# A change to a kernel

A Trainium2 kernel in raw Bass. Each change is traced through the code before it is run; then its result is given, and at the end why.

## The inputs

From the reference program:

~~~python
D_MODEL = 1024
BATCH = 1
SEQ = 512
DEPTH = 2
N_A_LAYERS = DEPTH // 2
N_B_LAYERS = DEPTH - N_A_LAYERS
HEAD_DIM = 64
ROPE_DIMS = HEAD_DIM // 4
ROPE_THETA = 500000.0
NORM_EPS = 1e-5
Q_BLOCK = 128
DIFF_HEADS = 6
DIFF_V_DIM = 2 * HEAD_DIM
DIFF_QK_WIDTH = DIFF_HEADS * 2 * HEAD_DIM
DIFF_V_WIDTH = DIFF_HEADS * DIFF_V_DIM
MEM_TOKENS = 256
MEM_HEADS = 4
MEM_Q_WIDTH = MEM_HEADS * HEAD_DIM
DIL_GROUPS = ((128, 1), (512, 4), (2048, 16))
DIL_HEADS = 12
DIL_BLOCK = 128
DIL_QK_WIDTH = len(DIL_GROUPS) * DIL_HEADS * HEAD_DIM
A_IN_WIDTH = 2 * DIFF_QK_WIDTH + DIFF_V_WIDTH + MEM_Q_WIDTH
B_IN_WIDTH = DIL_QK_WIDTH + MEM_Q_WIDTH
MIX_OUT_WIDTH = DIFF_V_WIDTH + MEM_Q_WIDTH
PEER_HEADS = 8
PEER_N_KEYS = 128
PEER_N_EXPERTS = PEER_N_KEYS ** 2
PEER_TOPK = 16
PEER_QUERY_DIM = 256
PEER_HALF = PEER_QUERY_DIM // 2
PEER_CHUNK = 128
kernel_name = "hybrid_diffattn_dilated_peer_yoco"
_drawn_inputs = setup_inputs
def setup_inputs(seed: int = 0) -> dict:
    key = jax.random.key(seed)
    ks = jax.random.split(key, 18)
    f32 = jnp.float32
    def nrm(k, shape, scale):
        return jax.random.normal(k, shape, f32) * scale
    def gain(k, shape):
        return 1.0 + 0.02 * jax.random.normal(k, shape, f32)
    D = D_MODEL
    return {
        "x": nrm(ks[0], (BATCH, SEQ, D), 1.0),
        "mem": nrm(ks[1], (BATCH, MEM_TOKENS, D), 1.0),
        "norm_mix": gain(ks[2], (DEPTH, D)),
        "a_w_in": nrm(ks[3], (N_A_LAYERS, D, A_IN_WIDTH), D ** -0.5),
        "a_lambda": nrm(ks[4], (N_A_LAYERS, 4, HEAD_DIM), 0.1),
        "a_subln": gain(ks[5], (N_A_LAYERS, DIFF_V_DIM)),
        "b_w_in": nrm(ks[6], (N_B_LAYERS, D, B_IN_WIDTH), D ** -0.5),
        "norm_mem": gain(ks[7], (DEPTH, D)),
        "w_mem_kv": nrm(ks[8], (DEPTH, D, 2 * MEM_Q_WIDTH), D ** -0.5),
        "w_out": nrm(ks[9], (DEPTH, MIX_OUT_WIDTH, D), MIX_OUT_WIDTH ** -0.5),
        "norm_ffn": gain(ks[10], (DEPTH, D)),
        "peer_wq": nrm(ks[11], (DEPTH, D, PEER_HEADS * PEER_QUERY_DIM), D ** -0.5),
        "peer_keys": nrm(ks[12], (DEPTH, PEER_HEADS, 2, PEER_N_KEYS, PEER_HALF), PEER_HALF ** -0.5),
        "peer_u": nrm(ks[13], (DEPTH, PEER_N_EXPERTS, D), D ** -0.5),
        "peer_v": nrm(ks[14], (DEPTH, PEER_N_EXPERTS, D), PEER_TOPK ** -0.5),
        "shared_norm": gain(ks[15], (D,)),
        "shared_w_kv": nrm(ks[16], (D, 2 * DIL_QK_WIDTH), D ** -0.5),
        "final_norm": gain(ks[17], (D,)),
    }
def setup_inputs(seed=0):
    import zlib
    import numpy as np
    out = dict(_drawn_inputs(seed))
    spreads = {}
    factors = {'a_lambda': 3.219,
     'norm_mem': 7.605,
     'shared_norm': 7.251,
     'final_norm': 8.28,
     'a_subln': 2.968,
     'norm_ffn': 2.975}
    for name, (base, spread) in spreads.items():
        noise = np.random.default_rng([zlib.crc32(name.encode()), seed]).standard_normal(out[name].shape)
        drawn = base * np.exp(spread * noise) if base else spread * noise
        out[name] = jnp.asarray(drawn.astype(out[name].dtype))
    for name, factor in factors.items():
        out[name] = (out[name] * factor).astype(out[name].dtype)
    return out
~~~

## The kernel

This version passes the check below. Parts that the changes do not touch are left out, as marked.

~~~python
import itertools
import math
from contextlib import ExitStack
import numpy as np
import concourse.bass as bass
from concourse import mybir
F32 = mybir.dt.float32
F32R = mybir.dt.float32r
BF16 = mybir.dt.bfloat16
F16 = mybir.dt.float16
U32 = mybir.dt.uint32
ALU = mybir.AluOpType
# ... lines 13 to 17 left out
S = 512
M = 256
HD = 64
KC = D // P
TT = S // P
# ... lines 23 to 27 left out
MEM_HEADS = 4
# ... lines 29 to 69 left out
class Program:
    def __init__(self):
        self.sync = self.gpsimd = self.tensor = self.scalar = self.vector = None
    def keep(self, engine):
        def decorate(f):
            if engine == "sync":
                self.sync = f
            elif engine == "gpsimd":
                self.gpsimd = f
            elif engine == "tensor":
                self.tensor = f
            elif engine == "scalar":
# ... lines 82 to 108 left out
def value_stage(nc, name, before, w_dram, gain, n_chunks, cw, h, n_near, out, raw, next_w):
    tiles = TT
    block = Program()
    st = Stage(nc, name)
    with st.ctx:
# ... lines 114 to 116 left out
        bank = st.ps("bank", [P, 4, 512])
# ... lines 118 to 145 left out
        def product(pe, c, t):
            n = c * tiles + t
            if n < 4:
                pe.wait_ge(before.x_added, 3 + n)
                pe.wait_ge(before.x_lo_ready, 2 * (t + 1))
            else:
                pe.wait_ge(moved, n - 3)
            for k in range(KC):
                if t == 0:
                    pe.wait_ge(lo_ready, c * KC + k + 1)
                if t == 0 and c == n_near:
                    pe.wait_ge(spread, 2 * (k + 1))
                for s, (a, b) in enumerate(((0, hi(c)), (0, lo(c)), (1, hi(c)))):
                    mm = pe.matmul(bank[:, n % 4, 0:cw], (h if c < n_near else far_h)[a][:, k, t * P:(t + 1) * P],
                                   b[:, k, :], start=(k == 0 and s == 0), stop=(k == KC - 1 and s == 2))
            mm.then_inc(summed, 1)
# ... lines 162 to 192 left out
        def _(pe):
            for c in range(n_chunks):
                for t in range(tiles):
                    if c or t:
                        product(pe, c, t)
# ... lines 198 to 207 left out
    block.sems, block.load_first, block.upper, block.lower = st.sems, load_first, upper, lower
    block.first_product = lambda pe: product(pe, 0, 0)
    return block
def dilated_stage(nc, name, ident, ident_b, masks, h, w_dram, gain, rope, v, mem, mem_dram, o, mix_dram, raw, next_w, merge):
# ... lines 212 to 216 left out
    EARLY = 2
    UP = DIL
    DIL_END = EARLY + UP * PAIRS
    UNITS = DIL_END + EARLY
# ... lines 221 to 226 left out
    both, near, peak, below, share, total = merge
# ... lines 228 to 236 left out
    block = Program()
    st = Stage(nc, name)
    with st.ctx:
# ... lines 240 to 252 left out
        bank = st.ps("bank", [P, 2, 512])
# ... lines 254 to 259 left out
        (hi_ready, lo_ready, summed, bank_free, shuffled, sin_ready, rot_done, scored, maxed, biased, exped, turned,
         t_moved, valued, copied, returned, inverted, o_moved, near_stored, near_loaded, shifted, cexped, combined, own,
         mem_k_loaded, mem_v_loaded) = [
            st.sem(s) for s in ("hi_ready", "lo_ready", "summed", "bank_free", "shuffled", "sin_ready", "rot_done",
                                "scored", "maxed", "biased", "exped", "turned", "t_moved", "valued", "copied",
                                "returned", "inverted", "o_moved", "near_stored", "near_loaded", "shifted", "cexped", "combined", "own",
# ... lines 266 to 275 left out
        def _(sp):
            def load(m):
                sp.dma_start(w[:, m % 2, :, :], w_dram[m]).then_inc(w_loaded[m % 2], 16)
            def store_near(i):
                sp.wait_ge(o_moved, EARLY + UP * (i + 1))
# ... lines 281 to 307 left out
        def _(pe, follow):
            def product(K):
                m, k = K // KC, K % KC
                pe.wait_ge(lo_ready, K + 1)
                if k == 0 and m >= 2:
                    pe.wait_ge(bank_free, m - 1)
                for s, (a, b) in enumerate(((w_hi, h_hi), (w_lo, h_hi), (w_hi, h_lo))):
                    mm = pe.matmul(bank[:, m % 2, :], a[:, m % 2, k, :], b[:, k, :],
                                   start=(k == 0 and s == 0), stop=(k == KC - 1 and s == 2))
                if k == KC - 1:
                    mm.then_inc(summed, 1)
            def scores(n):
# ... lines 320 to 323 left out
                elif n and is_dil(last):
                    pe.wait_ge(maxed, last + 1)
                elif n:
# ... lines 327 to 373 left out
            def turn_back(n):
                pe.wait_ge(copied, n + 1)
                if n:
                    pe.wait_ge(o_moved, n)
# ... lines 378 to 389 left out
            for K in range(LEAD * KC):
                product(K)
            for s in range(UNITS + 3):
                for K in range(first_step(s), first_step(s + 1)):
                    product(K)
                if DENSE < s < UNITS:
                    scores(s)
                if 0 <= s - 2 < UNITS:
# ... lines 398 to 400 left out
                if 0 <= s - 3 < UNITS - 1:
                    turn_back(s - 3)
                if 0 <= s - 1 < UNITS:
                    turn(s - 1)
                if s >= UNITS - 1:
                    if s - UNITS + 1 < TURNED:
                        follow.turn_o(pe, s - UNITS + 1)
        @block.keep("scalar")
        def _(act, follow):
# ... lines 410 to 446 left out
            for s in range(UNITS + 3):
                if DENSE + 1 < s and s - 1 < UNITS:
                    exps(s - 1)
                if 0 <= s - 3 < UNITS:
                    copy_output(s - 3)
                if 0 <= s - 2 < UNITS:
                    move_turned(s - 2)
                if s in (UNITS, UNITS + 1):
                    follow.upper_w(act, s - UNITS)
                    follow.upper_o(act, s - UNITS)
                if 0 <= s - 1 < UNITS and s <= DENSE + 1:
# ... lines 458 to 466 left out
        def _(dve, follow):
# ... lines 468 to 486 left out
            def rotate(m):
# ... lines 488 to 495 left out
                dve.tensor_tensor(to, crossed, straight, ALU.add).then_inc(rot_done, 1)
            def maximum(n):
# ... lines 498 to 502 left out
                if is_dil(n):
                    dve.wait_ge(turned, n - 1)
                    for hh in range(2):
                        for a in range(2):
                            ins = dve.tensor_tensor_reduce(
                                e[:, n % 2, hh, a, :], score_banks(n)[:, hh, a, :],
                                masks[:, min(place(n)[1], 1), a * HALF:(a + 1) * HALF], 1.0, LOWEST, ALU.add, ALU.max,
# ... lines 510 to 516 left out
            def finish(n):
                dve.wait_ge(returned, n + 1)
                if n:
                    dve.wait_ge(o_moved, n)
# ... lines 521 to 528 left out
                dve.tensor_tensor(to, o_ps[:, 0:2, :].rearrange("p a (h c) -> p a h c", c=HD),
                                  rec[:, :, :].unsqueeze(3).broadcast_to([P, 2, 2, HD]),
                                  ALU.mult).then_inc(o_moved, 1)
            def shift(i):
                far = both[:, i % 2, 1, :, :, :]
                dve.wait_ge(near_loaded, 16 * (i + 1))
                dve.wait_ge(o_moved, EARLY + UP * (i + 1))
# ... lines 536 to 539 left out
            def combine(i):
# ... lines 541 to 544 left out
                step(dve.tensor_tensor(total[:, :, :], share[:, 0, :, :], share[:, 1, :, :], ALU.add))
# ... lines 546 to 552 left out
                dve.tensor_tensor(o[:, :, 2 * i * HD:2 * (i + 1) * HD].rearrange("p r (h c) -> p r h c", c=HD),
                                  near[:, :, :, 0:HD], far[:, :, :, 0:HD], ALU.add).then_inc(combined, 1)
# ... lines 555 to 569 left out
            for s in range(UNITS + 4):
                if s in (UNITS + 2, UNITS + 3):
                    follow.lower_w(dve, s - UNITS - 2)
                    follow.lower_o(dve, s - UNITS - 2)
                if s == DENSE:
                    halves(TILES - 1)
                if 0 <= s - 1 < UNITS:
                    maximum(s - 1)
                if 0 <= s - 4 < UNITS:
                    finish(s - 4)
                for K in range(first_step(s), first_step(s + 1)):
                    rope_turn(K)
                    if K + KC < KSTEPS:
                        lower(K + KC)
                if s == DENSE:
                    sines(TILES - 1)
                    rotate(TILES - 1)
                if s >= 9 and (s - 9) % UP == 0 and (s - 9) // UP < PAIRS - 2:
                    shift((s - 9) // UP)
                if s >= 10 and (s - 10) % UP == 0 and (s - 10) // UP < PAIRS - 2:
                    combine((s - 10) // UP)
                if s == LATE:
                    shift(PAIRS - 2)
                if s == LATE + 1:
                    combine(PAIRS - 2)
            dve.wait_ge(combined, PAIRS - 1)
            dve.wait_ge(o_moved, UNITS)
        def turn_last(pe):
            pe.wait_ge(copied, UNITS)
            pe.wait_ge(o_moved, UNITS - 1)
            for a in range(2):
                mm = pe.transpose(o_ps[:, a, :], oT[:, a, :], ident[:, :])
            mm.then_inc(returned, 1)
    def o_ready(pe, f):
        if f < PAIRS - 1:
            pe.wait_ge(combined, f + 1)
        elif f >= PAIRS:
            pe.wait_ge(o_moved, EARLY if f == PAIRS else UNITS)
    block.sems, block.o_ready, block.next_loaded, block.late = st.sems, o_ready, next_loaded, turn_last
    block.near_stored, block.near_free = (near_stored, 16 * PAIRS), (combined, PAIRS - 1)
    return block
def front_stage(nc, a, consts, x, gains, rstd, h, mem0, mem_dram, raw, next_w, split, warm):
    PIECE = KC * P
    PIECES = 8
    RP = NR
    RW = 6
    AHEAD_F = 3
    EARLY_F = 3
    x_hi, x_lo = h
    ident, loads, narrowed, lam_rows, neg_lam = consts
    def piece_source(q):
        layer, kind, half = 1 - q // 4, q // 2 % 2, q % 2
        if kind == 0:
            return a[f"w_mem_k{layer}"][half]
        return a[f"w_mem_v{layer}"][0][:, half * (KC // 2):(half + 1) * (KC // 2), :]
    def by_vector(q):
        return q % 4 < 2
    with Stage(nc, "front") as st:
        memx = st.sb("memx", [P, MT, D])
        junk = st.sb("junk", [P, 2, D])
        ssq = st.sb("ssq", [P, MT + TT])
        mrstd = st.sb("mrstd", [P, MT])
        diag = st.sb("diag", [P, MT + TT, P])
        mem = [[st.sb(f"mem{layer}_{n}", [P, KC, M], F32R) for n in range(2)] for layer in range(2)]
        w = [st.sb(f"w{n}", [P, RW, PIECE], F32R) for n in range(2)]
        mem1 = st.sb("mem1", [P, 2, MT, M])
        dots = st.sb("dots", [P, 2])
        t_ps = st.ps("t_ps", [P, 4, 512])
        bank = st.ps("bank", [P, 4, 512])
        mem_loaded = [st.sem(f"mem_loaded{t}") for t in range(MT)]
        x_loaded = [st.sem(f"x_loaded{t}") for t in range(TT)]
        next_loaded = [st.sem(f"next_loaded{n}") for n in range(AHEAD)]
# ... lines 642 to 659 left out
        with nc.Block() as block:
# ... lines 661 to 697 left out
            def _(pe):
# ... lines 699 to 707 left out
                def turn_x(f):
                    if f == 0:
                        pe.wait_ge(mem_lo_ready[0], KC)
                        pe.wait_ge(mem_lo_ready[1], KC)
                    if f >= 4:
                        pe.wait_ge(x_lo_ready, f - 3)
                    for t in range(TT):
                        if f == 0:
                            pe.wait_ge(diag_ready, MT + t + 1)
                        mm = pe.matmul(t_ps[:, f % 4, t * P:(t + 1) * P], x[:, t, f * P:(f + 1) * P],
                                       diag[:, MT + t, :], start=True, stop=True)
                    mm.then_inc(x_turned, 1)
# ... lines 720 to 748 left out
                for layer, turn in enumerate((turn_mem, turn_x)):
# ... lines 750 to 828 left out
            def _(dve):
# ... lines 830 to 837 left out
                def square(t):
# ... lines 839 to 841 left out
                    dve.tensor_tensor_reduce(junk[:, 0, :], x[:, t, :], x[:, t, :], 1.0, 0.0, ALU.mult, ALU.add,
# ... lines 843 to 854 left out
                dve.tensor_tensor_reduce(junk[:, 0, :], memx[:, 0, :], memx[:, 0, :], 1.0, 0.0, ALU.mult, ALU.add,
                                         ssq[:, 0:1]).then_inc(mem_squared, 1)
                dve.wait_ge(mem_squared, MT)
                dve.tensor_scalar(ssq[:, 0:MT], ssq[:, 0:MT], 1.0 / D, EPS, ALU.mult, ALU.add).then_inc(mem_meaned, 1)
# ... lines 859 to 880 left out
                dve.tensor_scalar(ssq[:, MT:MT + TT], ssq[:, MT:MT + TT], 1.0 / D, EPS, ALU.mult,
                                  ALU.add).then_inc(x_meaned, 1)
# ... lines 883 to 900 left out
                for n in range(2):
                    dve.tensor_tensor_reduce(junk[:, 0, 0:HD], lam_rows[:, 2 * n * HD:(2 * n + 1) * HD],
                                             lam_rows[:, (2 * n + 1) * HD:(2 * n + 2) * HD], 1.0, 0.0,
                                             ALU.mult, ALU.add, dots[:, n:n + 1]).then_inc(dotted, 1)
# ... lines 905 to 915 left out
                step(dve.tensor_scalar(neg_lam, neg_lam, -LAMBDA_INIT, None, ALU.add))
# ... lines 917 to 921 left out
def first_mix_stage(nc, name, ident, ident_b, causal, h, w_feat, w_tok, rope, mem, o, neg_lam, subln, raw, next_w, ss, split, warm):
    NA = DIFF_HEADS
# ... lines 924 to 939 left out
    UNITS = [("mem", u) for u in range(MEM_HEADS)] + [("diff", hd, t) for hd in range(NA) for t in range(TT)]
    NUNITS = len(UNITS)
    last_unit = {hd: max(n for n, u in enumerate(UNITS) if u[:2] == ("diff", hd)) for hd in range(NA)}
# ... lines 943 to 946 left out
    ENDING = NUNITS - 1
    def first_step(s):
        return LEAD * KC + sum(QUOTA[:s])
    def is_diff(n):
        return UNITS[n][0] == "diff"
    def blocks(n):
        return UNITS[n][2] + 1 if is_diff(n) else 8
    def mem_place(n):
        u = UNITS[n][1]
# ... lines 956 to 960 left out
    block = Program()
    st = Stage(nc, name)
    with st.ctx:
# ... lines 964 to 974 left out
        stat = st.sb("stat", [P, NUNITS, 3, 4])
        junk = st.sb("junk", [P, P])
        bank = st.ps("bank", [P, 2, 512])
# ... lines 978 to 982 left out
        (v_loaded, hi_ready, lo_ready, summed, bank_free, shuffled, sin_ready, rot_done, scored, maxed, biased, exped,
         mixed, turned, t_moved, valued, inverted, o_moved, squared, meaned, rooted, normed, own) = [st.sem(s) for s in (
             "v_loaded", "hi_ready", "lo_ready", "summed", "bank_free", "shuffled", "sin_ready", "rot_done", "scored",
             "maxed", "biased", "exped", "mixed", "turned", "t_moved", "valued", "inverted", "o_moved", "squared",
# ... lines 987 to 1019 left out
        def _(pe, follow):
            def product(K):
                i, k = K // KC, K % KC
                what = ITEMS[i]
                if k == 0 and i >= 2:
                    pe.wait_ge(bank_free, i - 1)
                if what[0] == "v":
                    c, t = what[1:]
                    if t == 0 and k % 2 == 0:
                        pe.wait_ge(lo_ready, first_piece[f"v{c}"] + k // 2 + 1)
                    at = slice(t * P, (t + 1) * P)
                    for s, (a, b) in enumerate(((h_hi, wv_hi), (h_hi, wv_lo), (h_lo, wv_hi))):
                        mm = pe.matmul(bank[:, i % 2, 0:CW], a[:, k, at], b[:, k, :],
                                       start=(k == 0 and s == 0), stop=(k == KC - 1 and s == 2))
                else:
                    q = TILE_ITEMS.index(i)
                    if q >= AHEAD and k % (KC // 2) == 0:
                        pe.wait_ge(lo_ready, first_piece[q] + k // (KC // 2) + 1)
                    for s, (a, b) in enumerate(((w_hi, h_hi), (w_lo, h_hi), (w_hi, h_lo))):
                        mm = pe.matmul(bank[:, i % 2, :], a[:, q % 2, k, :], b[:, k, :],
                                       start=(k == 0 and s == 0), stop=(k == KC - 1 and s == 2))
                if k == KC - 1:
                    mm.then_inc(summed, 1)
            def scores(n):
# ... lines 1044 to 1046 left out
                elif n:
                    pe.wait_ge(exped, n - 1 if n > LAST else n)
                if is_diff(n):
                    _, hd, t = UNITS[n]
# ... lines 1051 to 1087 left out
            def output(n):
                pe.wait_ge(t_moved, n + 1)
                if n >= 2:
                    pe.wait_ge(o_moved, n - 1)
                if is_diff(n):
                    _, hd, t = UNITS[n]
# ... lines 1094 to 1108 left out
            for K in range(LEAD * KC):
                product(K)
            for s in range(NUNITS + 3):
                if s <= LAST:
                    for K in range(first_step(s), first_step(s + 1)):
                        product(K)
                if LAST < s < NUNITS:
                    scores(s)
                if s > ENDING:
                    if s - 2 < NUNITS:
                        turn(s - 2)
                    follow.turn_o(pe, s - ENDING - 1)
                if 0 <= s - 3 < NUNITS:
# ... lines 1122 to 1124 left out
                if 0 <= s - 2 < NUNITS and s <= ENDING:
# ... lines 1126 to 1129 left out
        def _(act, follow):
# ... lines 1131 to 1174 left out
            for s in range(NUNITS + 3):
                if ENDING <= s and s - 1 < NUNITS:
                    exps(s - 1)
                if 0 <= s - 3 < NUNITS:
                    move_turned(s - 3)
                if 0 <= s - 1 < NUNITS and s < ENDING:
                    exps(s - 1)
                if s == NUNITS + 1:
# ... lines 1183 to 1197 left out
        def _(dve, follow):
# ... lines 1199 to 1211 left out
            def denominators(n):
# ... lines 1213 to 1221 left out
                dve.scalar_tensor_tensor(out=e[:, n % 3, 0, 0:width], in0=e[:, n % 3, 1, 0:width],
                                         scalar=stat[:, n, 0, 2:3], in1=e[:, n % 3, 0, 0:width],
                                         op0=ALU.mult, op1=ALU.add).then_inc(mixed, 1)
            def finish(n):
                dve.wait_ge(valued, n + 1)
                dve.wait_ge(inverted, n + 1)
                if is_diff(n):
                    _, hd, t = UNITS[n]
                    to = o[:, t, hd * P:(hd + 1) * P]
                    dve.tensor_scalar(to, o_ps[:, n % 2, 0:P], stat[:, n, 0, 0:1], None, ALU.mult).then_inc(o_moved, 1)
                    dve.wait_ge(o_moved, n + 1)
                    dve.tensor_tensor_reduce(junk[:, :], to, to, 1.0, 0.0, ALU.mult, ALU.add,
                                             ss[:, hd, t:t + 1]).then_inc(squared, 1)
                else:
# ... lines 1236 to 1240 left out
                    dve.tensor_tensor(to, fr, by, ALU.mult).then_inc(o_moved, 1)
            def mean():
                at = slice(0, EARLY_HEADS)
                dve.wait_ge(squared, TT * EARLY_HEADS)
                dve.tensor_scalar(ss[:, at, :], ss[:, at, :], 1.0 / P, EPS, ALU.mult, ALU.add).then_inc(meaned, 1)
# ... lines 1246 to 1267 left out
            def rotate(i):
# ... lines 1269 to 1273 left out
                dve.tensor_tensor(kq[:, hd % 2, 0 if what == "q" else 1, :], tsin[:, :], tcos[:, :],
                                  ALU.add).then_inc(rot_done, 1)
# ... lines 1276 to 1293 left out
            def after_item(K):
# ... lines 1295 to 1307 left out
                elif K % KC == 0:
# ... lines 1309 to 1311 left out
            for s in range(NUNITS + 4):
                if 0 <= s - 1 < NUNITS:
                    maximum(s - 1)
                if s == NUNITS + 2:
                    follow.lower_o(dve, 0)
                if LAST <= s - 2 < NUNITS:
                    denominators(s - 2)
                if 0 <= s - 4 < NUNITS:
                    finish(s - 4)
                if s <= LAST:
                    for K in range(first_step(s), first_step(s + 1)):
                        after_item(K)
                if 0 <= s - 1 < LAST:
                    denominators(s - 1)
                if s == LAST:
                    follow.lower_w(dve, 0)
                    for K in range(KSTEPS, KSTEPS + KC):
                        after_item(K)
                if s == 0:
                    step(dve.tensor_scalar(subln[:, 1:2], subln[:, 0:1], 1.0 - LAMBDA_INIT, None, ALU.mult))
                if s == NUNITS + 1:
                    follow.lower_w(dve, 1)
                if s == MEAN:
                    mean()
                if s == MEAN + 3:
                    normalise()
            dve.wait_ge(normed, 1)
            dve.wait_ge(squared, TT * NA)
    def o_ready(pe, f):
        if f < EARLY_HEADS:
            pe.wait_ge(normed, 1)
        elif f >= NA:
            pe.wait_ge(o_moved, UNITS.index(("mem", MEM_HEADS - 1)) + 1)
    block.sems, block.o_ready, block.next_loaded = st.sems, o_ready, next_loaded
    block.late = lambda pe: None
    return block
def out_stage(nc, name, mixing, rows, ident, w_dram, q_dram, o, strided, o_gain, x_gain, x, rstd, h, ring, ss, merge, mix_dram, warm):
    HALF = D // 2
    BANKS = 4
    STRIDED_TO = DIL_HEADS * HD // P
    o_ahead = O_AHEAD[strided]
    HEADS_LEFT = range(DIFF_HEADS - 3, DIFF_HEADS)
    LEFT = slice(HEADS_LEFT[0], HEADS_LEFT[-1] + 1)
    PAIR = DIL_HEADS // 2 - 1
    W = HD + 2
    h_hi, h_lo = h
    raw, hi, lo = ring
    block = Program()
    st = Stage(nc, name)
    with st.ctx:
        w_hi = st.sb("w_hi", [P, KC, D], F32R)
        w_lo = st.sb("w_lo", [P, KC, D], F32R)
        junk = st.sb("junk", [P, 2, HALF])
        ssq = st.sb("ssq", [P, TT, 2])
        diag = st.sb("diag", [P, TT, P])
        t_ps = st.ps("t_ps", [P, BANKS, 512])
        bank = st.ps("bank", [P, 2, 2, 512])
        loaded = [st.sem(f"loaded{r}") for r in range(NR)]
        (w_hi_ready, w_lo_ready, o_turned, o_hi_ready, o_lo_ready, q_hi_ready, q_lo_ready, summed, added,
         squared, halved, meaned, rooted, inverted, diag_ready, x_turned, x_hi_ready, x_lo_ready, own, completed) = [
            st.sem(s) for s in (
                "w_hi_ready", "w_lo_ready", "o_turned", "o_hi_ready", "o_lo_ready", "q_hi_ready",
                "q_lo_ready", "summed", "added", "squared", "halved", "meaned", "rooted", "inverted", "diag_ready",
                "x_turned", "x_hi_ready", "x_lo_ready", "own", "completed")]
        head_meaned, head_rooted, near_loaded, shifted, cexped = [st.sem(s) for s in (
            "head_meaned", "head_rooted", "near_loaded", "shifted", "cexped")]
        def loads(n):
            return n // NR
# ... lines 1380 to 1393 left out
        def turn_o(pe, k):
            if k >= BANKS:
                pe.wait_ge(o_lo_ready, k - BANKS + 1)
            left = KC - 1 if strided else KC - len(HEADS_LEFT)
            if k >= left:
                pe.wait_ge(completed, k - left + 1)
            else:
                mixing.o_ready(pe, rows[k])
            at = slice(rows[k] * P, (rows[k] + 1) * P)
            for t in range(TT):
                mm = pe.transpose(o_place(k, t), o[:, t, at], ident[:, :])
            mm.then_inc(o_turned, 1)
        def upper_w(act, k):
            if k >= NR:
                act.wait_ge(loaded[k % NR], 16 * loads(k))
            else:
                act.wait_ge(mixing.next_loaded[k], 16)
# ... lines 1411 to 1416 left out
        def lower_w(dve, k):
            dve.wait_ge(w_hi_ready, k + 1)
            dve.tensor_tensor(w_lo[:, rows[k], :], raw[:, k % NR, :], w_hi[:, rows[k], :].bitcast(F32),
                              ALU.subtract).then_inc(w_lo_ready, 1)
        def lower_o(dve, k):
            f = rows[k]
            dve.wait_ge(o_hi_ready, k + 1)
            dve.scalar_tensor_tensor(out=o_columns(h_lo, f), in0=o_bank(k),
                                     scalar=1.0 if o_gain(f) is None else o_gain(f),
                                     in1=o_columns(h_hi, f).bitcast(F32), op0=ALU.mult,
                                     op1=ALU.subtract).then_inc(o_lo_ready, 1)
        @block.keep("sync")
        def _(sp):
            if strided:
                sp.wait_ge(*mixing.near_stored)
                sp.wait_ge(*mixing.near_free)
                sp.dma_start(merge[1][:, :, :, :].rearrange("p r h c -> p r (h c)"),
                             mix_dram[PAIR].rearrange("(j r) c -> j r c", r=DIL)).then_inc(near_loaded, 16)
            for n in range(NR, KC + NR):
                sp.wait_ge(w_lo_ready, n - NR + 1)
                sp.dma_start(raw[:, n % NR, :], w_dram[rows[n]] if n < KC else q_dram[n - KC])\
                    .then_inc(loaded[n % NR], 16)
            for r in range(NR):
                sp.wait_ge(loaded[r], 16 * loads(KC + r))
        @block.keep("tensor")
        def _(pe, query):
            def product(t, c, k):
                for s, (a, b) in enumerate(((h_hi, w_hi), (h_hi, w_lo), (h_lo, w_hi))):
                    mm = pe.matmul(bank[:, t % 2, c, :], a[:, rows[k], tokens(t)], b[:, rows[k], half(c)],
                                   start=(k == 0 and s == 0), stop=(k == KC - 1 and s == 2))
                if k == KC - 1:
                    mm.then_inc(summed, 1)
            def turn_x(t):
                pe.wait_ge(diag_ready, t + 1)
                for f in range(KC):
                    if t and f % 2 == 0:
                        pe.wait_ge(x_lo_ready, (t - 1) * BANKS + f // 2 + 1)
                    mm = pe.matmul(x_bank(f), x[:, t, f * P:(f + 1) * P], diag[:, t, :], start=True, stop=True)
                    if f % 2:
                        mm.then_inc(x_turned, 1)
# ... lines 1457 to 1478 stand in the diff
        def _(act):
            def head_root():
                act.wait_ge(head_meaned, 1)
                act.activation(ss[:, LEFT, :], ss[:, LEFT, :], ACT.Sqrt).then_inc(head_rooted, 1)
            def combine():
                below, share = merge[3:5]
                act.wait_ge(shifted, 1)
                act.activation(share[:, :, :, :], below[:, :, :, :], ACT.Exp, scale=SCALE).then_inc(cexped, 1)
            def squares(t):
                for c in range(2):
                    act.wait_ge(added, 2 * t + c + 1)
                    if t or c:
                        act.wait_ge(squared, 2 * t + c)
                    act.activation(junk[:, c, :], x[:, t, half(c)], ACT.Square,
                                   accum_out=ssq[:, t, c:c + 1]).then_inc(squared, 1)
                act.wait_ge(meaned, t + 1)
                act.activation(ssq[:, t, 1:2], ssq[:, t, 1:2], ACT.Sqrt).then_inc(rooted, 1)
            def upper_x(t):
                for b in range(BANKS):
                    act.wait_ge(x_turned, t * BANKS + b + 1)
                    for f in (2 * b, 2 * b + 1):
                        ins = act.activation(h_hi[:, f, tokens(t)], x_bank(f), ACT.Copy, scale=x_gain(f))
                    ins.then_inc(x_hi_ready, 1)
            for k in range(KC):
                if k >= W_AHEAD:
                    upper_w(act, k)
                if k >= o_ahead:
                    upper_o(act, k)
                if k == 0 and not strided:
                    head_root()
                if k == 3 and strided:
# ... lines 1510 to 1517 stand in the diff
                        act.wait_ge(loaded[n], 16 * loads(KC + n))
                        act.activation(hi[:, n, :], raw[:, n, :], ACT.Copy).then_inc(q_hi_ready, 1)
        @block.keep("vector")
        def _(dve):
            step = Steps(dve, own)
            def head_mean():
                dve.tensor_scalar(ss[:, LEFT, :], ss[:, LEFT, :], 1.0 / P, EPS, ALU.mult,
                                  ALU.add).then_inc(head_meaned, 1)
            def head_normalise(hd):
                if hd == HEADS_LEFT[0]:
                    dve.wait_ge(head_rooted, 1)
                    step(dve.reciprocal(ss[:, LEFT, :], ss[:, LEFT, :]))
                for t in range(TT):
                    to = o[:, t, hd * P:(hd + 1) * P]
                    ins = dve.tensor_scalar(to, to, ss[:, hd, t:t + 1], None, ALU.mult)
                ins.then_inc(completed, 1)
            def shift():
                both, near, peak, below = merge[0:4]
                far = both[:, PAIR % 2, 1, :, :, :]
                dve.wait_ge(near_loaded, 16)
                step(dve.tensor_tensor(peak[:, :, :], near[:, :, :, HD], far[:, :, :, HD], ALU.max))
                step(dve.tensor_tensor(below[:, 0, :, :], near[:, :, :, HD], peak[:, :, :], ALU.subtract))
                dve.tensor_tensor(below[:, 1, :, :], far[:, :, :, HD], peak[:, :, :],
                                  ALU.subtract).then_inc(shifted, 1)
            def shares():
                both, near, _, _, share, total = merge
                far = both[:, PAIR % 2, 1, :, :, :]
                dve.wait_ge(cexped, 1)
                step.mark(dve.tensor_tensor(share[:, 0, :, :], share[:, 0, :, :], near[:, :, :, HD + 1], ALU.mult))
                step(dve.tensor_tensor(share[:, 1, :, :], share[:, 1, :, :], far[:, :, :, HD + 1], ALU.mult))
                step(dve.tensor_tensor(total[:, :, :], share[:, 0, :, :], share[:, 1, :, :], ALU.add))
# ... lines 1549 to 1551 left out
            def combine():
# ... lines 1553 to 1560 left out
                dve.tensor_tensor(o[:, :, PAIR * P:(PAIR + 1) * P].rearrange("p r (h c) -> p r h c", c=HD),
                                  near[:, :, :, 0:HD], far[:, :, :, 0:HD], ALU.add).then_inc(completed, 1)
            def add(t):
                for c in range(2):
                    dve.wait_ge(summed, 2 * t + c + 1)
                    to = x[:, t, half(c)]
                    dve.tensor_tensor(to, bank[:, t % 2, c, :], to, ALU.add).then_inc(added, 1)
            def norm(t):
                dve.wait_ge(squared, 2 * t + 1)
                dve.tensor_scalar(ssq[:, t, 0:1], ssq[:, t, 0:1], 1.0 / D, EPS, ALU.mult,
                                  ALU.add).then_inc(halved, 1)
                dve.wait_ge(halved, t + 1)
                dve.wait_ge(squared, 2 * t + 2)
                dve.scalar_tensor_tensor(out=ssq[:, t, 1:2], in0=ssq[:, t, 1:2], scalar=1.0 / D, in1=ssq[:, t, 0:1],
                                         op0=ALU.mult, op1=ALU.add).then_inc(meaned, 1)
                dve.wait_ge(rooted, t + 1)
                dve.reciprocal(rstd[:, t:t + 1], ssq[:, t, 1:2]).then_inc(inverted, 1)
                dve.wait_ge(inverted, t + 1)
                dve.tensor_scalar(diag[:, t, :], ident[:, :], rstd[:, t:t + 1], None, ALU.mult).then_inc(diag_ready, 1)
            def lower_x(t):
                for b in range(BANKS):
                    dve.wait_ge(x_hi_ready, t * BANKS + b + 1)
                    for f in (2 * b, 2 * b + 1):
                        ins = dve.scalar_tensor_tensor(out=h_lo[:, f, tokens(t)], in0=x_bank(f), scalar=x_gain(f),
                                                       in1=h_hi[:, f, tokens(t)].bitcast(F32), op0=ALU.mult,
                                                       op1=ALU.subtract)
                    ins.then_inc(x_lo_ready, 1)
            if not strided:
                head_mean()
            for k in range(KC):
                if k >= W_AHEAD:
                    lower_w(dve, k)
                if k >= o_ahead:
                    lower_o(dve, k)
                if k - 1 in range(len(HEADS_LEFT)) and not strided:
                    head_normalise(HEADS_LEFT[k - 1])
                if k == 2 and strided:
                    shift()
# ... lines 1599 to 1607 stand in the diff
                        dve.wait_ge(q_hi_ready, n + 1)
                        dve.tensor_tensor(lo[:, n, :], raw[:, n, :], hi[:, n, :].bitcast(F32),
                                          ALU.subtract).then_inc(q_lo_ready, 1)
            dve.wait_ge(q_lo_ready, 2)
            dve.wait_ge(x_lo_ready, BANKS * TT)
    block.sems, block.query_loaded = st.sems, [(loaded[r], 16 * loads(KC + r)) for r in range(NR)]
    block.turn_o, block.upper_w, block.upper_o, block.lower_w, block.lower_o = turn_o, upper_w, upper_o, lower_w, lower_o
    block.query_split, block.x_added, block.x_turned, block.BANKS = q_lo_ready, added, x_lo_ready, BANKS
    return block
NQ = 2 * HEADS
NU = NK
FRONT = NQ + NU
BLOCKS = FRONT + NK
RG = 6
TD = TT - 1
SD = TD * P
NTD = SD // TB
def peer_stage(nc, name, before, ident, iota16, iota2, h, ring, src, x, rstd, rows_of, drams, warm, final=None, after=None):
    BATCH = 8
    GROUP = 4
    HELD = 2
    PIECES = 2
    LIFT = 2.0 ** 15
    TILE_BATCHES = P // BATCH
    BATCHES = TD * TILE_BATCHES
    ROUTE_PIECES = 9
    FULL = 4
    CANDS = FULL * TOPK + (TOPK - FULL) * FULL
    HK = HEADS * TOPK
    HALF = D // 2
# ... lines 1638 to 1687 left out
    block = Program()
    st = Stage(nc, name)
    with st.ctx:
# ... lines 1691 to 1739 left out
        bank = st.ps("bank", [P, TD, 2, 512])
# ... lines 1741 to 1752 left out
        (hi_ready, lo_pool, lo_dve, summed, taken, keys_loaded, scored, listed, own, shift_done, exped, routed, turned,
         cut, done, equal, rows_ready, cols_ready, multiplied, g_moved, weighted, w_hi_ready, w_lo_ready, x_loaded,
         xrow_ready, indexed, used, hidden, weighed, added, gain_loaded, x_stored, first_cols) = [st.sem(s) for s in (
             "hi_ready", "lo_pool", "lo_dve", "summed", "taken", "keys_loaded", "scored", "listed", "own", "shift_done",
             "exped", "routed", "turned", "cut", "done", "equal", "rows_ready", "cols_ready", "multiplied", "g_moved",
             "weighted", "w_hi_ready", "w_lo_ready", "x_loaded", "xrow_ready", "indexed", "used", "hidden", "weighed",
             "added", "gain_loaded", "x_stored", "first_cols")]
# ... lines 1760 to 1776 left out
        def wait_lo(eng, n):
            if n < READY:
                eng.wait_ge(before.query_split, n + 1)
            elif by_pool(n):
# ... lines 1781 to 1784 left out
        def _(sp):
# ... lines 1786 to 1796 left out
            def load_hidden(c):
                sp.wait_ge(w_lo_ready, 2 * (c - 1))
# ... lines 1799 to 1802 left out
            def load_gates(c):
# ... lines 1804 to 1806 left out
                else:
                    sp.wait_ge(w_lo_ready, 2 * (c - 1))
# ... lines 1809 to 1869 left out
        def _(pe):
            def product(n, half):
                if half == 0:
                    wait_lo(pe, n)
                    if n >= 2:
                        pe.wait_ge(taken, n - 1)
                first = 0 if n < NQ else P
                if n == 0:
                    first = S // 2
                for k in range(KC // 2 * half, KC // 2 * (half + 1)):
                    if n == 0 and k % 2 == 0:
                        pe.wait_ge(before.x_turned, (TT - 1) * before.BANKS + k // 2 + 1)
                    at = slice(k * P, (k + 1) * P)
                    for s, (a, b) in enumerate(((hi, x_hi), (lo, x_hi), (hi, x_lo))):
                        mm = pe.matmul(h_ps[:, n % 2, first:S], a[:, n % NH, at], b[:, k, first:S],
                                       start=(k == 0 and s == 0), stop=(k == KC - 1 and s == 2))
                if half:
                    mm.then_inc(summed, 1)
# ... lines 1888 to 1926 left out
            def values(n):
                j = n - FRONT
                c, b = j // CH, j % CH
                if b % HC == 0:
                    pe.wait_ge(w_lo_ready, 2 * c + b // HC + 1)
# ... lines 1932 to 1942 left out
            for n in range(FRONT):
                product(n, 0)
# ... lines 1945 to 1948 left out
                product(n, 1)
# ... lines 1950 to 1961 left out
            def turn_x(t):
                pe.wait_ge(diag_ready, t + 1)
                for f in range(KC):
                    if t and f % 4 == 0:
                        pe.wait_ge(x_lo_ready, 2 * (t - 1) + f // 4 + 1)
                    mm = pe.matmul(turn_ps[:, f // 4, (f % 4) * P:(f % 4 + 1) * P], x[:, t, f * P:(f + 1) * P],
                                   diag[:, t, :], start=True, stop=True)
                    if f % 4 == 3:
                        mm.then_inc(x_turned, 1)
# ... lines 1971 to 1974 left out
            pe.wait_ge(w_lo_ready, 2 * NCH)
            for t in range(TD):
                for c in range(2):
# ... lines 1978 to 1983 left out
                    if final is None and t and c == 0:
                        turn_x(t - 1)
            if final is None:
                turn_x(2)
                after().first_product(pe)
                turn_x(3)
        @block.keep("scalar")
        def _(act):
# ... lines 1992 to 2050 left out
            def x_squares(t):
                for c in range(2):
                    act.wait_ge(added, x_half_done(t, c))
# ... lines 2054 to 2109 left out
        def _(dve):
# ... lines 2111 to 2134 left out
            def route(t):
                step.mark(dve.tensor_copy(best_b[:, :, :, :],
                                          best_at[:, t, :, :].unsqueeze(3).broadcast_to([P, NQ, TOPK, 2])))
                for first, n_a, n_b in ((0, FULL, TOPK), (FULL, TOPK - FULL, FULL)):
                    at = slice(0, FULL * TOPK) if first == 0 else slice(FULL * TOPK, CANDS)
                    shape = [P, HEADS, n_a, n_b]
                    step.mark(dve.tensor_tensor(
                        cand[:, :, at].rearrange("p h (a b) -> p h a b", b=n_b),
                        best[:, t, 0:NQ:2, first:first + n_a].unsqueeze(3).broadcast_to(shape),
                        best[:, t, 1:NQ:2, 0:n_b].unsqueeze(2).broadcast_to(shape), ALU.add))
# ... lines 2145 to 2176 left out
                step.mark(dve.tensor_tensor(place_b[:, 0, :], pos_f[:, 0, :], pos_f[:, 1, :], ALU.add))
                step(dve.tensor_tensor(pos_f[:, 2, :], pos_f[:, 2, :], flat_f[:, :], ALU.mult))
                step(dve.tensor_tensor(place_b[:, 1, :], pos_f[:, 3, :], pos_f[:, 2, :], ALU.add))
# ... lines 2180 to 2182 left out
                for s in range(2):
# ... lines 2184 to 2195 left out
                    while n > 1:
                        step(dve.tensor_tensor(hit[:, 0:n, :], hit[:, 0:n, :], hit[:, n:2 * n, :], ALU.add))
                        n //= 2
                    step(dve.tensor_tensor(pick[:, s, :], hit[:, 0, :], hit[:, 1, :], ALU.add))
                yield
                dve.wait_ge(exped, t + 1)
                step(dve.tensor_reduce(gsum[:, :], gate[:, :, :], AX.X, ALU.add))
# ... lines 2203 to 2206 left out
                else:
                    step(dve.tensor_tensor(gate0[:, :].rearrange("p (h k) -> p h k", k=TOPK), gate[:, :, :], share,
                                           ALU.mult))
                    step(dve.scalar_tensor_tensor(out=index_f[:, :], in0=pick[:, 0, :], scalar=float(NK),
                                                  in1=pick[:, 1, :], op0=ALU.mult, op1=ALU.add))
# ... lines 2212 to 2250 left out
            def use_row(g):
                row, at = grow[:, g % RG, :], g % PAIRS
                dve.wait_ge(gathered[g % RG], 16 * (g // RG + 1))
                if g < PAIRS:
                    dve.tensor_tensor_reduce(row, row, xrow[:, :], 1.0, 0.0, ALU.mult, ALU.add,
# ... lines 2256 to 2261 left out
                else:
                    dve.wait_ge(used, g - 1)
                    dve.scalar_tensor_tensor(out=acc[:, at % 2, :], in0=row, scalar=w0[:, at:at + 1],
                                             in1=acc[:, at % 2, :], op0=ALU.mult, op1=ALU.add).then_inc(used, 1)
# ... lines 2266 to 2280 left out
            def lower_w(c, s):
                dve.wait_ge(w_hi_ready, 2 * c + s + 1)
                dve.tensor_tensor(half_of(w_lo, c, s), half_of(w_raw, c, s), half_of(w_hi, c, s).bitcast(F32),
                                  ALU.subtract).then_inc(w_lo_ready, 1)
            def add_rows(a):
# ... lines 2286 to 2288 left out
                else:
                    dve.wait_ge(added, 1)
                dve.tensor_tensor(x[:, 0, :], acc[:, a, :], x[:, 0, :], ALU.add).then_inc(added, 1)
            def add_halves(t):
                for c in range(2):
                    dve.wait_ge(halves_done, 2 * (t - 1) + c + 1)
                    to = x[:, t, half(c)]
                    dve.tensor_tensor(to, bank[:, t - 1, c, :], to, ALU.add).then_inc(added, 1)
                    if final is not None:
                        dve.wait_ge(added, 2 * t + c + 1)
# ... lines 2299 to 2302 left out
            def x_mean(t):
                dve.wait_ge(x_squared, 2 * t + 1)
                dve.tensor_scalar(ssq[:, t, 0:1], ssq[:, t, 0:1], 1.0 / D, EPS, ALU.mult,
                                  ALU.add).then_inc(x_halved, 1)
                dve.wait_ge(x_halved, t + 1)
                dve.wait_ge(x_squared, 2 * t + 2)
                dve.scalar_tensor_tensor(out=ssq[:, t, 1:2], in0=ssq[:, t, 1:2], scalar=1.0 / D,
                                         in1=ssq[:, t, 0:1], op0=ALU.mult, op1=ALU.add).then_inc(x_meaned, 1)
            def x_scale(t):
# ... lines 2312 to 2317 left out
                elif t == 0:
# ... lines 2319 to 2383 left out
    block.landing = grow[:, RG // 2:RG, :].rearrange("p r d -> p (r d)").rearrange("p (k f) -> p k f", f=SVW)
    block.sems, block.x_added, block.x_lo_ready, block.raw_free = st.sems, added, x_lo_ready, lambda eng, r: wait_lo(
        eng, BLOCKS - NR + r)
    return block
def layer_block(nc, mixing, mixed, experts, shared=None):
    with nc.Block() as block:
        @block.sync
        def _(sp):
            mixing.sync(sp)
# ... lines 2393 to 2397 left out
        def _(pool):
            if mixing.gpsimd is not None:
                mixing.gpsimd(pool)
            experts.gpsimd(pool)
        @block.tensor
        def _(pe):
            mixing.tensor(pe, mixed)
# ... lines 2405 to 2408 left out
        def _(act):
            mixing.scalar(act, mixed)
# ... lines 2411 to 2415 left out
        def _(dve):
            mixing.vector(dve, mixed)
# ... lines 2418 to 2421 left out
    nc.clear_and_free_semaphores(mixing.sems + mixed.sems + experts.sems + (shared.sems if shared is not None else []))
    nc.all_engine_barrier(sem_only=True)
def trunk(nc, a, out):
    with ExitStack() as ctx:
# ... lines 2426 to 2452 left out
        def mix_out(layer, mixing, o, strided, o_gain, ring, ss=None, merge=None):
            return out_stage(nc, f"o{layer}", mixing, ROWS[layer], ident, a[f"w_out{layer}"], a[f"w_peer_q{layer}"], o, strided, o_gain,
                      lambda f: gains[:, G_FFN0 + layer, f:f + 1], x, rstd, h, ring, ss, merge, mix_dram, warm)
        def peer(layer, ring, before, final=None, after=None):
# ... lines 2457 to 2583 left out
~~~

## The check

Each version is built for the chip and then run in the instruction-level simulator with its race detector on. The run must end, and the outputs must be finite and agree with the reference within bounds. A version can fail by a data race, a semaphore race, a deadlock, NaN or inf, wrong values, a read of memory that it has not written, or a refusal by the build. The simulator fills memory that was never written with NaN and refuses most reads of bytes that still belong to an earlier tile. The race detector takes semaphore waits and drains, with what follows from them, as order. Queue order serves between TensorE's matmuls and transposes, except in the row-tile case below; on another engine it does not order a compute instruction's write after an earlier compute instruction's read, whatever the distance. It also counts as data races, when nothing orders them, two engines on one PSUM bank and 32-partition quadrant, reads included; two matmuls from different row tiles of one tiling mode into one bank and quadrant; and two Pool instructions in which different Q7 cores both read or both write the same 16 partitions, the cores being counted from each operand's start partition. A wait on an engine's compute instruction covers its earlier compute instructions. Most reads of SBUF or PSUM bytes last written under another tensor's name are refused, padding included.

## Change 1, to the kernel above

~~~diff
--- before.py
+++ after.py
@@ -1457,22 +1457,25 @@
             for k in range(KC):
                 pe.wait_ge(o_lo_ready, k + 1)
                 pe.wait_ge(w_lo_ready, k + 1)
-                for c in range(2):
-                    product(0, c, k)
-                if k == 0:
-                    mixing.late(pe)
-                if k + 3 < KC - 1:
-                    turn_o(pe, k + 3)
-                if k == KC - 3:
-                    turn_o(pe, KC - 1)
-            for t in range(1, TT):
-                if t >= 2:
-                    pe.wait_ge(added, 2 * (t - 1))
+                for t in range(2):
+                    for c in range(2):
+                        product(t, c, k)
+                    if t == 0:
+                        if k == 0:
+                            mixing.late(pe)
+                        if k + 3 < KC - 1:
+                            turn_o(pe, k + 3)
+                        if k == KC - 3:
+                            turn_o(pe, KC - 1)
+            for t in range(2, TT):
+                pe.wait_ge(added, 2 * (t - 1))
                 for c in range(2):
                     for k in range(KC):
                         product(t, c, k)
-                    if c == 0:
-                        turn_x(t - 1)
+                    if t == 2:
+                        turn_x(c)
+                    elif c == 0:
+                        turn_x(2)
             query()
             turn_x(TT - 1)
         @block.keep("scalar")
@@ -1510,8 +1513,11 @@
                     combine()
             if strided:
                 act.activation(warm[:, 3:4], ident[:, 0:1], ACT.Sqrt)
+            squares(0)
+            squares(1)
             for t in range(TT):
-                squares(t)
+                if t >= 2:
+                    squares(t)
                 upper_x(t)
                 if t == 0:
                     for n in range(2):
@@ -1599,9 +1605,14 @@
                 if k == 4 and strided:
                     shares()
                     combine()
+            add(0)
+            add(1)
+            norm(0)
+            norm(1)
             for t in range(TT):
-                add(t)
-                norm(t)
+                if t >= 2:
+                    add(t)
+                    norm(t)
                 lower_x(t)
                 if t == 0:
                     for n in range(2):
~~~

### Trace

1. Inventory, in the diff's order.
 - PE, `k` loop: `product(t, c, k)` for t = 0 and 1 inside each k. Touches `bank[:, 0, 0:2]` and now `bank[:, 1, 0:2]` from k = 0, and `summed`. `mixing.late` and `turn_o` sit after the t = 0 pair, before the t = 1 pair.
 - PE, later tiles: t = 2, 3 only. `added` is waited at 2 and 4. `turn_x(0)` and `turn_x(1)` fall inside t = 2, `turn_x(2)` inside t = 3.
 - ACT: `squares(0)`, `squares(1)` move ahead of `upper_x(0)`. Touches `junk`, `ssq`, `squared`, `rooted`.
 - DVE: `add(0)`, `add(1)`, `norm(0)`, `norm(1)` move ahead of `lower_x(0)`. Touches `x`, `bank`, `ssq`, `rstd`, `diag`, `added`, `halved`, `meaned`, `inverted`, `diag_ready`.

2. Accumulation groups. `bank` is `[P, 2, 2, 512]`, so each (t, c) has its own 2 KiB bank. Do four open groups clear one another's bits? `start` is set at k = 0 once per bank; under the Trainium skill's PSUM page a `first_mm` clears only its own bank in the quadrants written. Closed. At k = 7 the `summed` increments run (0,0), (0,1), (1,0), (1,1), giving 1 to 4, as `dve.wait_ge(summed, 2 * t + c + 1)` expects.

3. Bank reuse at t = 2. `pe.wait_ge(added, 2)` precedes writes to `bank[:, 0]`; `add(0)` makes 1 and 2. At t = 3, `added` 4 comes from `add(1)`. Both adds precede `norm(0)`, which needs only ACT. Closed.

4. ACT and DVE cycle. DVE `norm(0)` waits `squared` 1 and 2; ACT `squares(0)` needs `added` 1, 2. ACT then waits `meaned` 1, supplied by `norm(0)`, and gives `rooted` 1. ACT `squares(1)` needs `added` 3, 4, `squared` 2 and 3, then `meaned` 2 from `norm(1)`. DVE finishes `diag_ready` 2. No cycle.

5. Turning x. After t = 2, c = 0 the PE runs `turn_x(0)` on `diag_ready` 1. ACT `upper_x(0)` waits `x_turned` 1 to 4, DVE `lower_x(0)` follows. After c = 1, `turn_x(1)` waits `x_lo_ready` 1 to 4, supplied by that `lower_x(0)`. `turn_x(2)` in t = 3 waits `diag_ready` 3 and `x_lo_ready` 5 to 8: DVE does `lower_x(0)`, `lower_x(1)`, `add(2)`, `norm(2)`, and `lower_x(1)` is produced before `add(2)`. `add(2)` needs `summed` 6, given in t = 2. No deadlock. `upper_x(0)` overwrites `h_hi` tokens of tile 0 only after `x_turned`, behind the PE's last read of them; likewise tile 1.

6. What owned `bank[:, 1]` before this stage? `t_ps` takes 4 banks and `bank` 4, all 8 of PSUM, while the mixing stage before it has its own `bank`, `o_ps` and others. So the out stage's banks overlie the mixing stage's. The PSUM lines of the mixing stage after `bank` are partly left out, so the place of `o_ps` is to be derived. Number the out stage's banks T0 to T3 for `t_ps`, and B00, B01, B10, B11.

7. Take layer 0, `first_mix_stage`: 4 + 6·4 = 28 units, `ENDING` = 27. PE issues `output(n)` at s = n + 3, the last being `output(27)` at s = 30. `output` waits `o_moved, n - 1`, so `output(27)` waits 26. The DVE reads `o_ps[:, n % 2, ...]` in `finish(n)` at s = n + 4: `finish(26)` at s = 30, `finish(27)` at s = 31. While the PE writes one half of `o_ps` the DVE may read the other, so under the bank rule the halves are in different banks: two banks.

8. Could `o_ps` be in T0 to T3? `follow.turn_o(pe, s - ENDING - 1)` issues k = 0, 1, 2 at s = 28, 29, 30, where finishes of late units are pending. The `o_place` line is left out, but `pe.wait_ge(o_lo_ready, k - BANKS + 1)` from k = 4 shows a rotation over the four `t_ps` banks. These turns wait only `mixing.o_ready`: `normed` 1 or `o_moved` 4. Those values do not cover the late finishes.

9. Is `normed` after `finish(27)`? `left` = 8 − 3 = 5, so k = 0 to 4 hold at most two memory rows, and one of k = 0, 1, 2 waits `normed`. That turn is issued before `output(27)`, which `finish(27)` needs through `valued` 28. If `normed` followed `finish(27)` the working kernel would deadlock. So `normed` precedes it. Hence turns 0 to 3 do not wait for `finish(27)`, and `turn_o(3)`, issued at k = 0, rules out the fourth bank of `t_ps` too.

10. Could `o_ps` be in B00 or B01? The old `product(0, c, 0)` waits `o_lo_ready` 1 and `w_lo_ready` 1. DVE gives the first by `follow.lower_o(dve, 0)` at s = 30, ahead of `finish(26)` and `finish(27)`; the second comes from `follow.lower_w(dve, 0)` at s = `LAST`. So B00 and B01 are written with both finishes possibly pending, and the version before is race free. By elimination the two banks of `o_ps` are B10 and B11, which is `bank[:, 1]`.

11. Does anything order the new `product(1, c, 0)` after those reads? The PE's last facts are `o_moved` 26, `o_lo_ready` 1, `w_lo_ready` 1. `mixing.late` is `lambda pe: None` here. `turn_o(3)` adds `normed` or `o_moved` 4. `finish(26)` makes `o_moved` 27 and `finish(27)` 28; neither is waited. In the old code t = 1 came after all eight k waits, and `o_lo_ready` 8 comes from DVE's out-stage work behind `finish(27)`. The interleave removes that cover.

12. The PE's start matmuls at k = 0 overwrite the banks from which `dve.tensor_scalar(to, o_ps[:, n % 2, 0:P], ...)` may still read. It is an unordered write against a read and a same bank and quadrant conflict. Even if timing is kind, the detector goes by waits.

13. The strided layer has the same exposure in outline: `turn_last` writes `o_ps` at k = 0, DVE reads it in its last `finish`, and `product(1, c, 0)` follows with no `o_moved, UNITS` wait before it. The bank of that `o_ps` is left out, so it adds no certainty.

14. Forecast. Steps 2 to 5 close the counts and cycles. Steps 10 and 11 leave PE writes to `bank[:, 1]` at k = 0 against the mixing stage's last `o_ps` reads unordered, in the first layer. Residual doubt is the unprinted PSUM layout, inferred by elimination. A data race should be reported first.

Verdict before the run: it fails with a data race (chance of passing: 12 in 100).

### Result

The version failed with a data race.

~~~text
PsumBankConflict: PSUM bank conflict (core 0): PE WRITE(o0_bank) and the earlier DVE READ(ma_o_ps) both use PSUM bank 6, partitions 0-31, and nothing orders them: the earlier instruction is DVE instruction #374 and engine PE is only synchronized with DVE instructions through #373.
Prior Instruction I-15571 : DVE TensorScalarPtr wait:S[ma_inverted]>=27 out=[dt.float32@layer0_o_set+2688:[[4096, 128], [1, 128]]] in=[dt.float32@ma_o_ps_set:[[1024, 128], [1, 128]], dt.float32@ma_stat_set+312:[[336, 128], [1, 1]]] op0=AluOpType.mult reverse0=False op1=AluOpType.bypass reverse1=False apply_transpose=False is_tensor_scalar_addr=False is_scalar_tensor_tensor=False is_tensor_tensor_scan=False negate_second_output=False  update:S[ma_o_moved]++1
Current Instruction I-3957 :  PE Matmult out=[dt.float32@o0_bank_set+1024:[[2048, 128], [1, 512]]] in=[dt.float32r@o0_w_hi_set:[[8192, 128], [1, 512]], dt.float32r@h_hi_set+128:[[4096, 128], [1, 128]]] start_tensor_calc=True stop_tensor_calc=False tile_size=(128, 128) tile_position=(0, 0) 
~~~

## Trying a fix

Step 11 found this: bank 6 of `ma_o_ps` is read by `finish(26)`, the DVE read waiting `ma_inverted` 27. PE knows `o_moved` 26 only. Step 13's strided exposure needs the same cure: each stage's `late` hook must supply the last `o_moved` before t = 1.

~~~diff
--- before.py
+++ after.py
@@ -601,4 +601,5 @@
                 mm = pe.transpose(o_ps[:, a, :], oT[:, a, :], ident[:, :])
             mm.then_inc(returned, 1)
+            pe.wait_ge(o_moved, UNITS)
     def o_ready(pe, f):
         if f < PAIRS - 1:
@@ -1344,5 +1345,5 @@
             pe.wait_ge(o_moved, UNITS.index(("mem", MEM_HEADS - 1)) + 1)
     block.sems, block.o_ready, block.next_loaded = st.sems, o_ready, next_loaded
-    block.late = lambda pe: None
+    block.late = lambda pe: pe.wait_ge(o_moved, NUNITS)
     return block
 def out_stage(nc, name, mixing, rows, ident, w_dram, q_dram, o, strided, o_gain, x_gain, x, rstd, h, ring, ss, merge, mix_dram, warm):
~~~

`o_moved` 28 covers both halves of `o_ps` in layer 0; `UNITS` covers the last `finish` in layer 1. That `finish` needs `returned`, incremented before the new wait, and the DVE's preceding `lower_o` calls need turns already issued, so no cycle appears. Both counts are final totals, which nothing overruns. The remaining risk is a left-out line that reads the t = 1 banks, or a later fault the first one hid. Chance of passing: 88 in 100.

The patched version passed the check.

The run confirms that waiting for the final `o_moved` in `mixing.late` clears the race and builds without deadlock; the patched version was not run on a chip. It cures the fault and keeps the interleave. It orders slightly more than the race needs: in layer 0 `turn_o(pe, 3)` now also waits for the last `finish`, where a wait just before the first t = 1 product would do. The strided hunk was not tested alone, so "needs the same cure" is unproven.

## Why change 1 failed

The deciding rule, from the check, is that two engines on one PSUM bank and quadrant need an order. Before the change, t = 1 came after all eight `o_lo_ready` waits, and the later of those come from the out stage's DVE work, behind `finish(26)` and `finish(27)`. `o_lo_ready` 1 alone does not, since `follow.lower_o(dve, 0)` precedes `finish(26)` at s = 30. A chip is exposed too: the Trainium skill's PSUM page reports `PSUM_COLLISION` and wrong read data for overlapping accesses, and the start matmul could also overwrite values not yet read (not run).

The trace in hindsight. Steps 10 and 11 decided it, and the run confirms both, which settles the layout doubt for this layer. The recount agrees: last `output` wait 26, `lower_o(dve, 0)` before `finish(26)`, `left` = 5. Step 13 is unproven. Its "no `o_moved, UNITS` wait before it" overlooks that `turn_o(3)` at k = 0 calls `mixing.o_ready`, which waits for `UNITS` if `rows[3]` is 7; the rows and that bank are left out. No run settles it, and the patched version waits for `UNITS` there explicitly. Steps 6 to 10 inferred the layout from the earlier version being race free.

To carry over. When a stage's first writes to a PSUM bank are moved earlier, find which earlier tensor occupied that bank and check that the writes are ordered after its last access by another engine, since the old loop's later waits may have been the only cover.
